# Four-layer transformer forward pass with three attentions and one convolution-pooling mixer

A Trainium2 kernel in raw Bass, and a series of changes to it. Each change is traced through the code, then its result is given.

The kernel streams weight chunks through a ring of three `raw` slots filled by the sync queue. The scalar engine copies each chunk into `whi`, the vector engine forms the remainder `wlo`, and the tensor engine sums the hi and lo products in PSUM. Projections of kind F use `bank[c % RING]`, projections that end in the residual `h` use the banks that `tbank` names, and the first attention passes transposed probabilities and outputs through `bank[6]` and value products through `bank[7]`. GpSimd computes the normalisation factors and the pooling sums. Every engine runs its own unrolled program, and only counted semaphores such as `w_hi`, `w_lo`, `w_used`, `copied`, `x_lo`, `mix_lo` and `probT_ok` order one engine against another.

## The inputs

The reference program's inputs, by name, type and shape:

~~~text
x: float32 [1, 256, 1024]
p: float32 [2, 1, 256, 256]
norm_mix: float32 [2, 1024]
norm_ffn: float32 [2, 1024]
norm_ple: float32 [2, 1024]
norm_final: float32 [1024]
da_w_qkv: float32 [1, 1024, 3072]
da_w_o: float32 [1, 1024, 1024]
da_lambda_q1: float32 [1, 64]
da_lambda_k1: float32 [1, 64]
da_lambda_q2: float32 [1, 64]
da_lambda_k2: float32 [1, 64]
da_subln: float32 [1, 128]
na_w_qkv: float32 [1, 1024, 3072]
na_b_qkv: float32 [1, 3072]
na_rpb: float32 [1, 16, 15, 31]
na_w_o: float32 [1, 1024, 1024]
ffn_w_gate: float32 [2, 1024, 2816]
ffn_w_up: float32 [2, 1024, 2816]
ffn_w_down: float32 [2, 2816, 1024]
ple_w_proj: float32 [2, 256, 1024]
ple_w_gate: float32 [2, 1024, 1024]
mix_norm_g_2: float32 [2, 1024]
ffn_norm_g_2: float32 [2, 1024]
final_norm_g_2: float32 [1024]
ev_w_in_2: float32 [1, 1024, 2048]
ev_conv_w_2: float32 [1, 3, 512]
ev_pool_w_2: float32 [1, 4, 128, 128]
ev_pool_scale_2: float32 [1, 512]
ev_w_out_2: float32 [1, 1024, 1024]
od_w_in_2: float32 [1, 1024, 3080]
od_b_f_2: float32 [1, 8]
od_w_out_2: float32 [1, 1024, 1024]
rel_bias_2: float32 [32, 8]
ffn_w_in_2: float32 [2, 1024, 5632]
ffn_conv_w_2: float32 [2, 3, 2816]
ffn_conv_b_2: float32 [2, 2816]
ffn_w_out_2: float32 [2, 2816, 1024]
~~~

## The kernel

This version passes the check below. Parts that the changes do not touch are left out, as marked.

~~~python
from contextlib import ExitStack
import numpy as np
import concourse.bass as bass
from concourse import mybir
F32 = mybir.dt.float32
F32R = mybir.dt.float32r
ALU = mybir.AluOpType
ACT = mybir.ActivationFunctionType
X = mybir.AxisListType.X
P = 128
D = 1024
S = 256
KT = D // P
TT = S // P
FFN = 2816
FT = FFN // P
HEADS = 16
PAIRS = HEADS // 2
DH = 64
GRID_W = 64
LAM_INIT = 0.2
MASKED = -1e30
RING = 3
CHUNK = KT * 256
NORM_EPS = 1e-6
SUBLN_EPS = 1e-5
COL_BQK, COL_EVCONV, COL_PSCALE = 0, 16, 28
COL_CONV = (32, 32 + 3 * FT)
COL_CONVB = (32 + 6 * FT, 32 + 7 * FT)
COL_SUBLN = 32 + 8 * FT
COL_BF = COL_SUBLN + 1
NCOLS = COL_BF + 1
C_ID, C_DIST, C_COLM, C_CAUS, C_SEL, NCONST = 0, 128, 640, 704, 1088, 1104
# ... lines 34 to 50 left out
PLAN, START, TINDEX, NCHUNKS = make_plan()
COUNT = {name: n for name, _, n in PLAN}
NORMS = ("mix0", "ffn0", "ple0", "mix1", "ffn1", "ple1", "mid", "mix2", "ffn2", "mix3", "ffn3",
         "final")
NORM = {name: n for n, name in enumerate(NORMS)}
XNORM = {name: n for n, name in enumerate(m for m in NORMS if m != "mid")}
UNITS = 2 * PAIRS
SC_BASE = (0, UNITS, 2 * UNITS)
TR_BASE = (0, PAIRS, PAIRS + UNITS)
MIX_BASE = {"wo0": 0, "wo1": 8, "evout": 16, "wo3": 18}
ATTENTIONS = (("qk0", "wo0"), ("qk1", "wo1"), ("qk3", "wo3"))
STEPS = 2 * (8 + 4)
COPY_BASE = {"qk0": 0, "qk1": 8, "ev": 16, "qk3": 24}
def mixer_kernel(nc, w, small, cols, consts, evconst, out):
    with ExitStack() as ctx:
        def sb(name, shape, dt=F32, c=ctx):
            return c.enter_context(nc.sbuf_tensor(name, shape, dt))
        def sem(name):
            return ctx.enter_context(nc.semaphore(name))
# ... lines 70 to 98 left out
        ctx.enter_context(nc.sbuf_tensor("bias_region", [P, HEADS * 6 * GRID_W], F32))
# ... lines 100 to 126 left out
        ctx.enter_context(nc.sbuf_tensor("mix_region", [P, region], F32))
        bank = [ctx.enter_context(nc.psum_tensor(f"bank{b}", [P, 512], F32)) for b in range(8)]
# ... lines 129 to 196 left out
        rpb_dram = nc.dram_tensor("rpb_scratch", [GRID_W, HEADS * 15 * 31], F32,
                                  kind="Internal").ap()
        t5_dram = nc.dram_tensor("t5_scratch", [P, 8, 384], F32, kind="Internal").ap()
# ... lines 200 to 203 left out
        def pcol(i):
            return col[:, i:i + 1]
        def slot8(t, c):
            return t[:, c % RING, :].rearrange("p (k n) -> p k n", k=KT)
        def slot2(t, c):
            return t[:, c % RING, :].rearrange("p (k n) -> p k n", k=2)
        def tbank(t, n, proj=False):
            return bank[(0 if proj else 4) + 2 * t + n]
        def chunk_sources(name, i):
            W = w[name]
            if name[:3] == "ffn":
                first, second = W
                r = [m[:, P * i:P * (i + 1)].rearrange("(k p) n -> p k n", p=P)
                     for m in (first, second)]
                return r
            if dict((n, k) for n, k, _ in PLAN)[name] == "F":
                if name[:2] == "qk":
                    col0 = P * qk_tile(i)
                else:
                    col0 = 256 * (EV_ORDER[i] if name == "ev" else i)
                r = W[:, col0:col0 + 256].rearrange("(k p) n -> p k n", p=P)
                return [r[:, 0:4, :], r[:, 4:8, :]]
            r = W[256 * i:256 * (i + 1), :].rearrange("(k p) n -> p k n", p=P)
            return [r[:, 0:1, :], r[:, 1:2, :]]
        EV_ORDER = (6, 7, 2, 3, 4, 5, 0, 1)
        def qk_tile(i):
            return 8 * (i % 2) + 2 * (i // 2)
        block = ctx.enter_context(nc.Block())
        @block.sync
        def _(sp):
            for t in range(TT):
                sp.dma_start(h[:, t, :], w["x"][t * P:(t + 1) * P, :]).then_inc(x_in, 16)
            for name, kind, n in PLAN:
                for i in range(n):
# ... lines 238 to 241 left out
                    if name[:3] == "ffn":
                        dst = [slot8(raw, c)[:, :, P * a:P * (a + 1)] for a in range(2)]
                    elif kind == "F":
                        dst = [slot8(raw, c)[:, 4 * a:4 * (a + 1), :] for a in range(2)]
                    else:
                        dst = [slot2(raw, c)[:, a:a + 1, :] for a in range(2)]
                    for a in range(2):
                        sp.dma_start(dst[a], src[a]).then_inc(w_in[c % RING], 16)
            for t in range(TT):
                sp.wait_ge(hn_ok, 4 * XNORM["final"] + 2 * t + 2)
# ... lines 252 to 254 left out
        def _(gp):
            steps = [0]
            def link(ins):
                steps[0] += 1
                ins.then_inc(g_step, 1)
                gp.wait_ge(g_step, steps[0])
            gp.dma_start(cst[:], consts).then_inc(const_in, 16)
            gp.dma_start(col[:], cols).then_inc(const_in, 16)
            def load_gamma(n):
                gp.dma_start(gam[:, n % 2, :], w["gammas"][n].partition_broadcast(P)
                             ).then_inc(gam_in[n % 2], 16)
            def load_p(layer):
                gp.dma_start(praw[:], w["p"][layer].rearrange("(k p) t -> p k t", p=P)
                             ).then_inc(p_in, 16)
# ... lines 269 to 300 left out
            for layer in range(2):
                rstd(NORM[f"mix{layer}"])
                if layer == 0:
# ... lines 304 to 308 left out
                    load_neighbourhood()
                    for j in range(PAIRS):
                        gp.wait_ge(o_sq, j + 1)
                        link(nc.gpsimd.tensor_scalar(ostat[:, 1, j, :], ostat[:, 0, j, :],
# ... lines 313 to 321 left out
                if layer == 0:
                    gp.wait_ge(w_used, START["proj0"] + 1)
                    load_p(1)
            rstd(NORM["mid"])
            rstd(NORM["mix2"])
            gp.wait_ge(w_used, START["gate1"] + COUNT["gate1"])
            gp.dma_start(onehot[:], w["onehot"]).then_inc(t5_in, 16)
            gp.dma_start(relb[:], w["rel_bias"]).then_inc(t5_in, 16)
            gp.dma_start(pw[:], w["pool_w"].rearrange("g c d -> c g d")).then_inc(ev_in, 16)
            gp.dma_start(icnt[:], evconst).then_inc(ev_in, 16)
            link(nc.gpsimd.memset(pool[:, :, :, 0:16], 0.0))
            gp.wait_ge(copied, COPY_BASE["ev"] + 2)
            at = 0
            for level in range(4):
                n, to = 1 << level, 2 if at == 1 else 1
                link(nc.gpsimd.tensor_tensor(pool[:, to, level:4, 16:16 + S],
                                             pool[:, at, level:4, 16:16 + S],
                                             pool[:, at, level:4, 16 - n:16 - n + S], ALU.add))
                at = to
            gp.wait_ge(ev_in, 32)
            for g in range(4):
                to = 1 if g % 2 == 0 else 2
                link(nc.gpsimd.tensor_tensor(pool[:, to, g, 16:16 + S], pool[:, to, g, 16:16 + S],
                                             icnt[:, g, :], ALU.mult))
                nc.gpsimd.tensor_tensor(pool[:, to, g, 16:16 + S], pool[:, to, g, 16:16 + S],
                                        pool[:, 0, g, 16:16 + S], ALU.subtract).then_inc(pool_ok, 1)
            gp.wait_ge(t5_sb, 1)
            gp.dma_start(t5_dram.rearrange("q h m -> h q m"),
# ... lines 350 to 368 left out
        def _(ac):
            steps = [0]
            def link(ins):
                steps[0] += 1
                ins.then_inc(a_step, 1)
                ac.wait_ge(a_step, steps[0])
            def split(c):
                if c >= NCHUNKS:
                    return
                ac.wait_ge(w_in[c % RING], 32 * (c // RING + 1))
                if c >= RING:
                    ac.wait_ge(w_used, c - RING + 1)
                nc.scalar.copy(whi[:, c % RING, :], raw[:, c % RING, :]).then_inc(w_hi, 1)
            def split_p(layer):
                ac.wait_ge(p_in, 16 * (layer + 1))
                if layer:
                    ac.wait_ge(w_used, START["proj0"] + 1)
                nc.scalar.copy(phi[:], praw[:]).then_inc(p_hi, 1)
            def norm(name, late):
                n = NORM[name]
                for t in range(TT):
                    if n == 0:
                        ac.wait_ge(x_in, 32)
                    else:
                        ac.wait_ge(h_ok, 4 * (n - 1) + 2 * t + 2)
                    nc.scalar.activation(hn[:, t, :], h[:, t, :], ACT.Square,
                                         accum_out=tiny[:, t:t + 1]).then_inc(ssq, 1)
                for c in late:
                    split(c)
                if name in ("mid", "final"):
                    return
                for t in range(TT):
                    for i in range(2):
                        ac.wait_ge(tr_x, 4 * XNORM[name] + 2 * t + i + 1)
                        nc.scalar.copy(xhi[:, 4 * i:4 * i + 4, t * P:(t + 1) * P],
                                       bank[4 + 2 * t + i][:].rearrange("p (k q) -> p k q", k=4)
                                       ).then_inc(x_hi, 1)
            def copy_out(name, i):
                c = START[name] + i
                src = bank[c % RING]
                ac.wait_ge(w_used, c + 1)
                if name == "qk1":
                    if i == 0:
                        ac.wait_ge(cst_ok, 1)
                    for f in range(2):
                        to = qk_tile(i) + f
                        ins = nc.scalar.activation(qkT[:, to, :], src[:, f * S:(f + 1) * S],
                                                   ACT.Identity, bias=pcol(COL_BQK + to),
                                                   scale=0.125 if i % 2 == 0 else 1.0)
                    ins.then_inc(copied, 1)
                elif name == "ev":
                    e = EV_ORDER[i]
                    if e < 6:
                        dst = z[:, 2 * e:2 * e + 2, :]
                    else:
                        dst = pool[:, 0, 2 * e - 12:2 * e - 10, 16:16 + S]
                    ins = nc.scalar.copy(dst, src[:].rearrange("p (f t) -> p f t", f=2))
                    ins.then_inc(copied, 1)
                else:
                    dst = qkT[:, qk_tile(i):qk_tile(i) + 2, :].rearrange("p f t -> p (f t)")
                    nc.scalar.activation(dst, src[:], ACT.Copy, scale=0.125 if i % 2 == 0 else 1.0
                                         ).then_inc(copied, 1)
            def t_splits(name, skip=1):
                for i in range(COUNT[name] - skip):
                    split(START[name] + i + RING)
            def attention(a):
                base, units = SC_BASE[a], UNITS
                def exps(u):
                    ac.wait_ge(max_ok, base + u + 1)
                    for t in range(TT):
                        off, n = span(a, t)
                        ins = nc.scalar.activation(prob[:, u % 4, off:off + n],
                                                   prob[:, u % 4, off:off + n], ACT.Exp,
                                                   bias=nmax[:, u, t:t + 1],
                                                   accum_out=sums[:, u, t:t + 1])
                    ins.then_inc(exp_ok, 1)
                def take_T(u):
                    k = TR_BASE[a] + u
                    ac.wait_ge(prob_tr, k + 1)
                    if k >= 2:
                        ac.wait_ge(pv_out, k - 1)
                    n = 512 if a < 2 else 384
                    nc.scalar.copy(probT[:, k % 2, 0:n], bank[6][:, 0:n]).then_inc(probT_ok, 1)
                def square_o(j):
                    ac.wait_ge(pv_out, j + 1)
                    for t in range(TT):
                        ins = nc.scalar.activation(osq[:, t, :], bank[7][:, t * P:(t + 1) * P],
                                                   ACT.Square, accum_out=ostat[:, 0, j, t:t + 1])
                    ins.then_inc(o_sq, 1)
                def take_o(j):
                    if a == 0:
                        if j == 0:
                            ac.wait_ge(cst_ok, 1)
                        ac.wait_ge(o_tr, j + 1)
                        nc.scalar.activation(ohi[a][:, j, :], bank[6][:, 0:S], ACT.Copy,
                                             scale=pcol(COL_SUBLN)).then_inc(mix_hi, 1)
                    else:
                        ac.wait_ge(pv_out, TR_BASE[a] + 2 * j + 2)
                        nc.scalar.copy(ohi[a][:, j, :], bank[7][:, 0:S]).then_inc(mix_hi, 1)
                qk = ATTENTIONS[a][0]
                for s in range(STEPS):
                    u = s - 4
                    if a == 0:
                        if s % 2 == 0 and s >= 8:
                            take_o((s - 8) // 2)
                        if s % 2 == 1 and 7 <= s < 23:
                            take_T((s - 7) // 2)
                    else:
                        if s % 2 == 1 and s >= 7 and (s - 7) // 2 < PAIRS:
                            take_o((s - 7) // 2)
                        if 1 <= u < units + 1:
                            take_T(u - 1)
                    if 0 <= u < units:
                        exps(u)
                    if a == 0 and s % 2 == 1 and 7 <= s < 23:
                        square_o((s - 7) // 2)
                    if s % 2 == 1:
                        if s < 16:
                            copy_out(qk, s // 2)
                        if s < STEPS - 1:
                            split(START[qk] + s // 2 + RING)
            def ffn(layer):
                name = f"ffn{layer}"
                conv = layer >= 2
                c0, base = START[name], FT * layer
                def hi(j):
                    ac.wait_ge(mul_ok, base + j + 1)
                    nc.scalar.copy(hidhi[:, j, :], mul[:, j % 3, :]).then_inc(hid_hi, 1)
                for j in range(FT):
                    b = bank[(c0 + j) % RING]
                    ac.wait_ge(w_used, c0 + j + 1)
                    if j >= 3:
                        ac.wait_ge(mul_ok, base + j - 2)
                    if conv:
                        o = COL_CONV[layer - 2] + 3 * j
# ... lines 504 to 506 left out
                        if j:
                            hi(j - 1)
                        ac.wait_ge(conv_ok, FT * (layer - 2) + j + 1)
                        nc.scalar.activation(act[:, j % 3, :], act[:, j % 3, :], ACT.Silu
                                             ).then_inc(silu_ok, 1)
# ... lines 512 to 518 left out
            norm("mix0", list(range(RING)))
            ac.wait_ge(lam_sum, 2)
            nc.scalar.activation(tiny[:, 58:60], tiny[:, 56:58], ACT.Exp).then_inc(lam_exp, 1)
            split_p(0)
            for layer in range(2):
# ... lines 524 to 534 left out
                for t in range(TT):
                    if t == 0:
                        ac.wait_ge(t0_out, TINDEX[f"gate{layer}"] + 1)
                    else:
                        ac.wait_ge(w_used, START[f"gate{layer}"] + 4)
                    for n in range(2):
                        nc.scalar.activation(hn[:, t, n * 512:(n + 1) * 512], tbank(t, n)[:],
# ... lines 542 to 544 left out
            for i in range(8):
                copy_out("ev", i)
                split(START["ev"] + i + RING)
            ac.wait_ge(ya_ok, 1)
            nc.scalar.copy(xhi[:, 0:4, :], ya[:]).then_inc(mix_hi, 1)
            ac.wait_ge(pool_out, 4)
            for g in range(4):
                ins = nc.scalar.activation(xhi[:, 4 + g, :], bank[4 + g][:, 0:S], ACT.Copy,
                                           scale=pcol(COL_PSCALE + g))
            ins.then_inc(mix_hi, 1)
            t_splits("evout")
            norm("ffn2", [START["evout"] + 3 + RING])
            ffn(2)
            t_splits("down2")
            norm("mix3", [START["down2"] + FT // 2 - 1 + RING])
            cf = START["f3"]
            split(cf + RING)
            fb = bank[cf % RING][:, 0:S]
            link(nc.scalar.activation(osb_f(prob)[0], fb, ACT.Abs, bias=pcol(COL_BF)))
            link(nc.scalar.activation(osb_f(prob)[0], osb_f(prob)[0], ACT.Exp, scale=-1.0))
            nc.scalar.activation(osb_f(prob)[0], osb_f(prob)[0], ACT.Ln, bias=1.0
                                 ).then_inc(f_log, 1)
            t_splits("v3", 0)
            attention(2)
            norm("ffn3", [START["wo3"] + 3 + RING])
            ffn(3)
            t_splits("down3", 0)
            norm("final", [])
        @block.vector
        def _(ve):
            steps = [0]
            def link(ins):
                steps[0] += 1
                ins.then_inc(d_step, 1)
                ve.wait_ge(d_step, steps[0])
            def split(c):
                if c >= NCHUNKS:
                    return
                ve.wait_ge(w_hi, c + 1)
                nc.vector.tensor_tensor(wlo[:, c % RING, :], raw[:, c % RING, :],
                                        whi[:, c % RING, :].bitcast(F32), ALU.subtract
                                        ).then_inc(w_lo, 1)
# ... lines 587 to 590 left out
            def norm(name, late, early=()):
                n = NORM[name]
                for t in range(TT):
                    ve.wait_ge(gam_in[n % 2], 16 * (n // 2 + 1))
                    ve.wait_ge(rstd_ok, 2 * n + t + 1)
                    to = h if name == "mid" else hn
                    for i in range(2):
                        half_row = slice(i * 512, (i + 1) * 512)
                        nc.vector.scalar_tensor_tensor(
                            out=to[:, t, half_row], in0=h[:, t, half_row],
                            scalar=tiny[:, 4 + t:5 + t], in1=gam[:, n % 2, half_row],
                            op0=ALU.mult, op1=ALU.mult
                        ).then_inc(h_ok if name == "mid" else hn_ok, 1)
                for c in early:
                    split(c)
                if name not in ("mid", "final"):
                    for t in range(TT):
                        for i in range(2):
                            ve.wait_ge(x_hi, 4 * XNORM[name] + 2 * t + i + 1)
                            lo_of(xlo, xhi, t, i, None).then_inc(x_lo, 1)
                for c in late:
                    split(c)
# ... lines 613 to 620 left out
            def t_ready(name, t):
                if t == 0:
                    ve.wait_ge(t0_out, TINDEX[name] + 1)
                else:
                    ve.wait_ge(w_used, START[name] + COUNT[name])
            def t_splits(name, skip=1):
                for i in range(COUNT[name] - skip):
                    split(START[name] + i + RING)
            def update(name, proj=False):
                for t in range(TT):
                    t_ready(name, t)
                    for n in range(2):
                        hs = h[:, t, n * 512:(n + 1) * 512]
                        nc.vector.tensor_tensor(hs, tbank(t, n, proj)[:], hs, ALU.add
                                                ).then_inc(h_ok, 1)
            def take_v(name):
                for t in range(TT):
                    t_ready(name, t)
                    for n in range(2):
                        to = v[:, t, n * 512:(n + 1) * 512]
                        if name == "v1":
                            ve.wait_ge(vbias_in, 16)
                            ins = nc.vector.tensor_tensor(to, tbank(t, n)[:],
                                                          vbias[:, n * 512:(n + 1) * 512], ALU.add)
                        else:
                            ins = nc.vector.tensor_copy(to, tbank(t, n)[:])
                        ins.then_inc(v_ok, 1)
            def attention(a):
                base, units = SC_BASE[a], UNITS
                def bias_max(u):
                    ve.wait_ge(sc_out, base + u + 1)
                    if a == 0:
                        if u >= 4:
                            ve.wait_ge(prob_tr, (u - 4) // 2 + 1)
                    elif u >= 4:
                        ve.wait_ge(prob_tr, TR_BASE[a] + u - 3)
                    b, pr = bank[4 + u % 2], prob[:, u % 4, :]
                    if a == 0:
                        link_free(nc.vector.scalar_tensor_tensor(
                            out=pr, in0=dist, scalar=-(2.0 ** -(u // 2 + 1)), in1=b[:],
                            op0=ALU.mult, op1=ALU.add), base + u)
                    elif a == 1:
                        if u == 0:
                            ve.wait_ge(nab_ok, 1)
                        nc.vector.tensor_tensor(pr[:, 0:S], b[:, 0:S], nab[:, u, P:P + S], ALU.add)
                        link_free(nc.vector.tensor_tensor(pr[:, S:2 * S], b[:, S:2 * S],
                                                          nab[:, u, 0:S], ALU.add), base + u)
                    else:
                        if u == 8:
                            ve.wait_ge(t5_ok, 1)
                        bias = causal if u < 8 else t5b[:, u - 8, :]
                        link_free(nc.vector.tensor_tensor(pr[:, 0:384], b[:, 0:384], bias, ALU.add),
                                  base + u)
                    if a < 2:
                        ins = nc.vector.tensor_reduce(nmax[:, u, :],
                                                      pr.rearrange("p (t k) -> p t k", t=TT),
                                                      X, ALU.max, negate=True)
                    else:
                        for t in range(TT):
                            off, n = span(a, t)
                            ins = nc.vector.tensor_reduce(nmax[:, u, t:t + 1], pr[:, off:off + n],
                                                          X, ALU.max, negate=True)
                    ins.then_inc(max_ok, 1)
                def link_free(ins, k):
                    ins.then_inc(sc_free, 1)
                    ve.wait_ge(sc_free, k + 1)
                def normalise(u):
# ... lines 688 to 708 left out
                    ins.then_inc(prob_ok, 1)
                def norm_o(j):
                    ve.wait_ge(o_rstd, j + 1)
                    if j:
                        ve.wait_ge(o_tr, j)
                    for t in range(TT):
                        ins = nc.vector.tensor_scalar(onrm[:, t, :], bank[7][:, t * P:(t + 1) * P],
                                                      ostat[:, 2, j, t:t + 1], None, ALU.mult)
                    ins.then_inc(o_norm, 1)
                def lo_out(j):
                    ve.wait_ge(mix_hi, MIX_BASE[ATTENTIONS[a][1]] + j + 1)
                    if a == 0:
                        ins = nc.vector.scalar_tensor_tensor(
                            out=olo[a][:, j, :], in0=bank[6][:, 0:S], scalar=pcol(COL_SUBLN),
                            in1=ohi[a][:, j, :].bitcast(F32), op0=ALU.mult, op1=ALU.subtract)
                    else:
                        ins = nc.vector.tensor_tensor(olo[a][:, j, :], bank[7][:, 0:S],
                                                      ohi[a][:, j, :].bitcast(F32), ALU.subtract)
                    ins.then_inc(mix_lo, 1)
                if a == 0:
                    ve.wait_ge(lam_exp, 1)
                    link(nc.vector.tensor_tensor(tiny[:, 61:62], tiny[:, 59:60], tiny[:, 58:59],
                                                 ALU.subtract))
                    link(nc.vector.tensor_scalar(tiny[:, 60:61], tiny[:, 61:62], -LAM_INIT, None,
                                                 ALU.add))
                for s in range(STEPS):
                    u = s - 4
                    if a > 0 and s % 2 == 1 and s >= 7 and (s - 7) // 2 < PAIRS:
                        lo_out((s - 7) // 2)
                    if 0 <= u < units:
                        bias_max(u)
                    if a == 0:
                        if s % 2 == 0 and s >= 8:
                            lo_out((s - 8) // 2)
                        if s % 2 == 1 and 7 <= s < 23:
                            norm_o((s - 7) // 2)
                    if s % 2 == 0 and s >= 2:
                        split(START[ATTENTIONS[a][0]] + s // 2 - 1 + RING)
                    if 0 <= u < units:
                        normalise(u)
            def ffn(layer):
                name = f"ffn{layer}"
# ... lines 751 to 789 left out
            for layer in range(2):
                qk, vn, wo = f"qk{layer}", f"v{layer}", f"wo{layer}"
                t_splits(vn)
                take_v(vn)
                split(START[vn] + 3 + RING)
                attention(layer)
                update(wo, proj=True)
# ... lines 797 to 808 left out
                        g = hn[:, t, n * 512:(n + 1) * 512]
                        link(nc.vector.tensor_tensor(g, tbank(t, n, True)[:], g, ALU.mult))
                        hs = h[:, t, n * 512:(n + 1) * 512]
                        nc.vector.tensor_tensor(hs, g, hs, ALU.add).then_inc(h_ok, 1)
                norm("mix1" if layer == 0 else "mid", [START[f"gate{layer}"] + 3 + RING])
            norm("mix2", [])
            for i in range(6):
                split(START["ev"] + i + RING)
            ve.wait_ge(copied, COPY_BASE["ev"] + 6)
            link(nc.vector.tensor_tensor(cval[:], z[:, 4:8, :], z[:, 8:12, :], ALU.mult))
            for tap in range(3):
                for i in range(4):
                    wc = pcol(COL_EVCONV + 3 * i + 2 - tap)
# ... lines 822 to 824 left out
                    else:
                        ins = nc.vector.scalar_tensor_tensor(
                            out=ya[:, i, tap:S], in0=cval[:, i, 0:S - tap], scalar=wc,
                            in1=ya[:, i, tap:S], op0=ALU.mult, op1=ALU.add)
                    if i == 3:
                        link(ins)
            for i in (6, 7):
                split(START["ev"] + i + RING)
            ve.wait_ge(copied, COPY_BASE["ev"] + 8)
            nc.vector.tensor_tensor(ya[:], ya[:], z[:, 0:4, :], ALU.mult).then_inc(ya_ok, 1)
            ve.wait_ge(t5_row, 1)
            nc.vector.tensor_copy(t5row[:], bank[3][0:8, 0:384]).then_inc(t5_sb, 1)
            ve.wait_ge(mix_hi, MIX_BASE["evout"] + 1)
            nc.vector.tensor_tensor(xlo[:, 0:4, :], ya[:], xhi[:, 0:4, :].bitcast(F32),
                                    ALU.subtract).then_inc(mix_lo, 1)
            ve.wait_ge(mix_hi, MIX_BASE["evout"] + 2)
            for g in range(4):
                ins = nc.vector.scalar_tensor_tensor(
                    out=xlo[:, 4 + g, :], in0=bank[4 + g][:, 0:S], scalar=pcol(COL_PSCALE + g),
                    in1=xhi[:, 4 + g, :].bitcast(F32), op0=ALU.mult, op1=ALU.subtract)
            ins.then_inc(mix_lo, 1)
            t_splits("evout")
            update("evout")
            norm("ffn2", [START["evout"] + 3 + RING])
            ffn(2)
            t_splits("down2")
            update("down2")
            norm("mix3", [START["down2"] + FT // 2 - 1 + RING])
            cf = START["f3"]
            split(cf + RING)
            ve.wait_ge(f_log, 1)
            lg, mn = osb_f(prob)
            link(nc.vector.tensor_scalar(mn, bank[cf % RING][:, 0:S], pcol(COL_BF), 0.0, ALU.add,
                                         ALU.min))
            link(nc.vector.tensor_tensor(mn, mn, lg, ALU.subtract))
            ones = prob[:, 2, 0:S]
            link(nc.vector.memset(ones, 1.0))
            link(nc.vector.tensor_tensor_scan(lg, ones, mn, 0.0, ALU.mult, ALU.add))
            ve.wait_ge(f_base, 2)
            nc.vector.tensor_copy(fmov[0:8, :, :], lg[0:8, :].unsqueeze(1).to_broadcast([8, 8, S])
                                  ).then_inc(f_ok, 1)
            nc.vector.tensor_copy(fstat[32:40, :, :],
                                  lg[32:40, :].unsqueeze(1).to_broadcast([8, 8, S])
                                  ).then_inc(f_ok, 1)
            t_splits("v3")
            take_v("v3")
            split(START["v3"] + 3 + RING)
            attention(2)
            update("wo3", proj=True)
            norm("ffn3", [START["wo3"] + 3 + RING])
            ffn(3)
# ... lines 876 to 879 left out
        def _(pe):
            mm = nc.tensor.matmul
            def norm(name):
                n = XNORM[name]
                for t in range(TT):
                    if n == 0:
                        pe.wait_ge(const_in, 32)
                    for i in range(2):
                        pe.wait_ge(hn_ok, 4 * n + 2 * t + i + 1)
                        for k in range(4 * i, 4 * i + 4):
                            ins = nc.tensor.transpose(
                                bank[4 + 2 * t + i][:, (k % 4) * P:(k % 4 + 1) * P],
                                hn[:, t, k * P:(k + 1) * P], ident)
                        ins.then_inc(tr_x, 1)
            def x_ready(name, t, i):
                pe.wait_ge(x_lo, 4 * XNORM[name] + 2 * t + i + 1)
            def f_tile(name, i, f, last, norm_name=None):
                c = START[name] + i
                hi, lo = slot8(whi, c), slot8(wlo, c)
# ... lines 899 to 906 left out
                if last:
                    ins.then_inc(w_used, 1)
            def f_chunk(name, i, norm_name=None):
                for f in range(2):
                    f_tile(name, i, f, f == 1, norm_name if f == 0 else None)
            def t_piece(name, i, t, ah, al, proj=False):
                c, n_chunks = START[name] + i, COUNT[name]
                hi, lo = slot2(whi, c), slot2(wlo, c)
                pe.wait_ge(w_lo, c + 1)
                ts = slice(t * P, (t + 1) * P)
                for kk in range(2):
                    k = 2 * i + kk
                    first, last = i == 0 and kk == 0, i == n_chunks - 1 and kk == 1
                    for n in range(2):
                        mm(tbank(t, n, proj)[:], ah[:, k, ts], hi[:, kk, n * 512:(n + 1) * 512],
                           start=first, stop=False)
                    for n in range(2):
                        mm(tbank(t, n, proj)[:], ah[:, k, ts], lo[:, kk, n * 512:(n + 1) * 512],
                           start=False, stop=False)
                    for n in range(2):
                        ins = mm(tbank(t, n, proj)[:], al[:, k, ts],
                                 hi[:, kk, n * 512:(n + 1) * 512], start=False, stop=last)
                if t == TT - 1:
                    ins.then_inc(w_used, 1)
                elif i == n_chunks - 1:
                    ins.then_inc(t0_out, 1)
            def t_op(name, ah, al, ready=None, proj=False):
# ... lines 934 to 936 left out
                    for t in range(TT):
                        t_piece(name, i, t, ah, al, proj)
            def t_op_normed(name, norm_name):
                for i in range(0, COUNT[name], 2):
                    for t in range(TT):
                        for k in range(2):
                            x_ready(norm_name, t, 1)
                            t_piece(name, i + k, t, xhi, xlo)
            def f_copied(name, norm_name):
                for i in range(COUNT[name]):
                    if i >= RING:
                        pe.wait_ge(copied, COPY_BASE[name] + i - RING + 1)
                    f_chunk(name, i, norm_name if i == 0 else None)
            def ffn(layer, norm_name):
                for j in range(FT):
                    if j >= RING:
                        pe.wait_ge(mul_ok, FT * layer + j - RING + 1)
                    f_chunk(f"ffn{layer}", j, norm_name if j == 0 else None)
            def down(layer):
                def ready(i):
                    pe.wait_ge(hid_lo, FT * layer + 2 * i + 2)
                t_op(f"down{layer}", hidhi, hidlo, ready)
            def attention(a):
                base, units = SC_BASE[a], UNITS
                qk, wo = ATTENTIONS[a]
                def scores(u):
                    j, m = u // 2, u % 2
                    rows = slice(DH * m, DH * (m + 1))
                    if u % 4 == 0:
                        pe.wait_ge(copied, COPY_BASE[qk] + 2 * (u // 4) + 2)
                    if u >= 2:
                        pe.wait_ge(sc_free, base + u - 1)
                    for t in range(TT):
                        off, n = span(a, t)
                        forget = a == 2 and u < 8
                        ts = slice(t * P, (t + 1) * P)
                        dst = bank[4 + u % 2][:, off:off + n]
                        ins = mm(dst, qkT[rows, j, ts], qkT[rows, 8 + j, 0:n], start=True,
                                 stop=not forget)
                        if forget:
                            ins = mm(dst, fstat[:, u, ts], fmov[:, u, 0:n], start=False, stop=True)
                    ins.then_inc(sc_out, 1)
                def transposes(u):
                    k = TR_BASE[a] + u
                    pe.wait_ge(prob_ok, k + 1)
                    if k >= 1:
                        pe.wait_ge(probT_ok, k)
                    if a == 0 and u >= 1:
                        pe.wait_ge(mix_lo, u)
                    src = prob[:, (2 * u if a == 0 else u) % 4, :]
                    for kt in range(TT):
                        for t in range(TT):
                            off, n = span(a, t)
                            if kt * P >= n:
                                continue
                            ins = nc.tensor.transpose(bank[6][:, tcol(a, kt, t):
                                                              tcol(a, kt, t) + P],
                                                      src[:, off + kt * P:off + (kt + 1) * P],
                                                      ident)
                    ins.then_inc(prob_tr, 1)
                def times_v(u):
                    k = TR_BASE[a] + u
                    pe.wait_ge(probT_ok, k + 1)
                    pt, b = probT[:, k % 2, :], bank[7]
                    if a == 0:
                        if u:
                            pe.wait_ge(o_norm, u)
                        for t in range(TT):
                            for kt in range(TT):
                                ins = mm(b[:, t * P:(t + 1) * P],
                                         pt[:, tcol(a, kt, t):tcol(a, kt, t) + P],
                                         v[:, kt, u * P:(u + 1) * P], start=(kt == 0),
                                         stop=(kt == TT - 1))
                    else:
                        j, m = u // 2, u % 2
                        if j and m == 0:
                            pe.wait_ge(mix_lo, MIX_BASE[wo] + j)
                        rows = slice(DH * m, DH * (m + 1))
                        for kt in range(TT):
                            q0 = P if a == 2 and kt == 1 else 0
                            ins = mm(b[rows, q0:S], v[:, kt, u * DH:(u + 1) * DH],
                                     pt[:, tcol(a, kt, q0 // P):tcol(a, kt, 1) + P],
                                     start=(kt == 0), stop=(kt == TT - 1))
                    ins.then_inc(pv_out, 1)
                def o_transposes(j):
                    pe.wait_ge(o_norm, j + 1)
                    pe.wait_ge(probT_ok, j + 1)
                    for t in range(TT):
                        ins = nc.tensor.transpose(bank[6][:, t * P:(t + 1) * P], onrm[:, t, :],
                                                  ident)
                    ins.then_inc(o_tr, 1)
                for s in range(STEPS):
                    u = s - 4
                    if s == 4:
                        pe.wait_ge(v_ok, 4 * (a + 1))
                        if a == 2:
                            pe.wait_ge(f_ok, 2)
                    if 0 <= u < units:
                        scores(u)
                    if a == 0:
                        if s % 2 == 0 and s >= 8:
                            o_transposes((s - 8) // 2)
                        if s % 2 == 1 and 7 <= s < 23:
                            times_v((s - 7) // 2)
                    elif 1 <= u < units + 1:
                        transposes(u - 1)
                    if s < 16:
                        if s % 2 == 0 and s // 2 >= RING:
                            pe.wait_ge(copied, COPY_BASE[qk] + s // 2 - RING + 1)
                        f_tile(qk, s // 2, s % 2, s % 2 == 1)
                    else:
                        i = (s - 16) // 2
                        if s == 16:
                            pe.wait_ge(copied, COPY_BASE[qk] + 8)
                        pe.wait_ge(mix_lo, MIX_BASE[wo] + 2 * i + 2)
                        t_piece(wo, i, s % 2, ohi[a], olo[a], proj=True)
                    if a == 0:
                        if s % 2 == 0 and 6 <= s < 22:
                            transposes((s - 6) // 2)
                    elif 1 <= u < units + 1:
                        times_v(u - 1)
            for layer in range(2):
                norm(f"mix{layer}")
                t_op_normed(f"v{layer}", f"mix{layer}")
                attention(layer)
# ... lines 1062 to 1069 left out
            norm("mix2")
            f_copied("ev", "mix2")
            pe.wait_ge(t5_in, 32)
            mm(bank[3][0:8, 0:384], relb[:], onehot[:], start=True, stop=True).then_inc(t5_row, 1)
            for g in range(4):
                pe.wait_ge(pool_ok, g + 1)
                if g == 0:
                    pe.wait_ge(ev_in, 32)
                mm(bank[4 + g][:, 0:S], pw[:, g, :], pool[:, 1 if g % 2 == 0 else 2, g, 16:16 + S],
                   start=True, stop=True).then_inc(pool_out, 1)
            pe.wait_ge(mix_lo, MIX_BASE["evout"] + 2)
            t_op("evout", xhi, xlo)
            norm("ffn2")
# ... lines 1083 to 1093 left out
def span(a, t):
    return (t * S, S) if a < 2 else ((0, P) if t == 0 else (P, S))
def tcol(a, kt, t):
    return kt * S + t * P if a < 2 or kt == 0 else S
def osb_f(prob):
    return prob[:, 0, 0:S], prob[:, 1, 0:S]
def constants():
# ... lines 1101 to 1109 left out
    c[:, C_COLM:C_COLM + GRID_W] = np.where(np.tile(inside, (2, 1)), 0.0, MASKED)
# ... lines 1111 to 1123 left out
def by_tile(a):
    a = a.reshape(a.shape[0] // P, P, -1)
    return a.transpose(1, 0, 2).reshape(P, -1)
def kernel(**inputs):
# ... lines 1128 to 1167 left out
    w = {k: nc.dram_tensor(f"in_{k}", a.shape, mybir.dt.from_np(a.dtype),
                           kind="ExternalInput").ap() for k, a in arrays.items()}
    out = nc.dram_tensor("out", (S, D), F32, kind="ExternalOutput").ap()
# ... lines 1171 to 1187 left out
~~~

## The check

Each version is built for the chip and then run in the instruction-level simulator with its race detector on. The run must end, and the outputs must be finite and agree with the reference within bounds. A version can fail by a data race (a PSUM bank conflict among them), a semaphore race, a deadlock, NaN or inf, wrong values, a read of memory that it has not written, or a refusal by the build. The simulator fills memory that was never written with NaN and refuses most reads of bytes that still belong to an earlier tile.

## Change 1, to the kernel above

This one passes the check and is taken as given; a later change starts from it.

~~~diff
--- before.py
+++ after.py
@@ -812,7 +812,7 @@
                         nc.vector.tensor_tensor(hs, g, hs, ALU.add).then_inc(h_ok, 1)
                 norm("mix1" if layer == 0 else "mid", [START[f"gate{layer}"] + 3 + RING])
             norm("mix2", [])
-            for i in range(6):
+            for i in range(8):
                 split(START["ev"] + i + RING)
             ve.wait_ge(copied, COPY_BASE["ev"] + 6)
             link(nc.vector.tensor_tensor(cval[:], z[:, 4:8, :], z[:, 8:12, :], ALU.mult))
@@ -828,9 +828,6 @@
                             in1=ya[:, i, tap:S], op0=ALU.mult, op1=ALU.add)
                     if i == 3:
                         link(ins)
-            for i in (6, 7):
-                split(START["ev"] + i + RING)
-            ve.wait_ge(copied, COPY_BASE["ev"] + 8)
             nc.vector.tensor_tensor(ya[:], ya[:], z[:, 0:4, :], ALU.mult).then_inc(ya_ok, 1)
             ve.wait_ge(t5_row, 1)
             nc.vector.tensor_copy(t5row[:], bank[3][0:8, 0:384]).then_inc(t5_sb, 1)
~~~

## Change 2, on top of change 1

~~~diff
--- before.py
+++ after.py
@@ -217,15 +217,11 @@
                      for m in (first, second)]
                 return r
             if dict((n, k) for n, k, _ in PLAN)[name] == "F":
-                if name[:2] == "qk":
-                    col0 = P * qk_tile(i)
-                else:
-                    col0 = 256 * (EV_ORDER[i] if name == "ev" else i)
+                col0 = P * qk_tile(i) if name[:2] == "qk" else 256 * i
                 r = W[:, col0:col0 + 256].rearrange("(k p) n -> p k n", p=P)
                 return [r[:, 0:4, :], r[:, 4:8, :]]
             r = W[256 * i:256 * (i + 1), :].rearrange("(k p) n -> p k n", p=P)
             return [r[:, 0:1, :], r[:, 1:2, :]]
-        EV_ORDER = (6, 7, 2, 3, 4, 5, 0, 1)
         def qk_tile(i):
             return 8 * (i % 2) + 2 * (i // 2)
         block = ctx.enter_context(nc.Block())
@@ -330,7 +326,7 @@
             gp.dma_start(pw[:], w["pool_w"].rearrange("g c d -> c g d")).then_inc(ev_in, 16)
             gp.dma_start(icnt[:], evconst).then_inc(ev_in, 16)
             link(nc.gpsimd.memset(pool[:, :, :, 0:16], 0.0))
-            gp.wait_ge(copied, COPY_BASE["ev"] + 2)
+            gp.wait_ge(copied, COPY_BASE["ev"] + 8)
             at = 0
             for level in range(4):
                 n, to = 1 << level, 2 if at == 1 else 1
@@ -417,11 +413,10 @@
                                                    scale=0.125 if i % 2 == 0 else 1.0)
                     ins.then_inc(copied, 1)
                 elif name == "ev":
-                    e = EV_ORDER[i]
-                    if e < 6:
-                        dst = z[:, 2 * e:2 * e + 2, :]
-                    else:
-                        dst = pool[:, 0, 2 * e - 12:2 * e - 10, 16:16 + S]
+                    if i < 6:
+                        dst = z[:, 2 * i:2 * i + 2, :]
+                    else:
+                        dst = pool[:, 0, 2 * i - 12:2 * i - 10, 16:16 + S]
                     ins = nc.scalar.copy(dst, src[:].rearrange("p (f t) -> p f t", f=2))
                     ins.then_inc(copied, 1)
                 else:
@@ -558,12 +553,13 @@
             t_splits("down2")
             norm("mix3", [START["down2"] + FT // 2 - 1 + RING])
             cf = START["f3"]
-            split(cf + RING)
+            ac.wait_ge(w_used, cf + 1)
             fb = bank[cf % RING][:, 0:S]
             link(nc.scalar.activation(osb_f(prob)[0], fb, ACT.Abs, bias=pcol(COL_BF)))
             link(nc.scalar.activation(osb_f(prob)[0], osb_f(prob)[0], ACT.Exp, scale=-1.0))
             nc.scalar.activation(osb_f(prob)[0], osb_f(prob)[0], ACT.Ln, bias=1.0
                                  ).then_inc(f_log, 1)
+            split(cf + RING)
             t_splits("v3", 0)
             attention(2)
             norm("ffn3", [START["wo3"] + 3 + RING])
@@ -847,9 +843,8 @@
             t_splits("down2")
             update("down2")
             norm("mix3", [START["down2"] + FT // 2 - 1 + RING])
+            ve.wait_ge(f_log, 1)
             cf = START["f3"]
-            split(cf + RING)
-            ve.wait_ge(f_log, 1)
             lg, mn = osb_f(prob)
             link(nc.vector.tensor_scalar(mn, bank[cf % RING][:, 0:S], pcol(COL_BF), 0.0, ALU.add,
                                          ALU.min))
@@ -863,6 +858,7 @@
             nc.vector.tensor_copy(fstat[32:40, :, :],
                                   lg[32:40, :].unsqueeze(1).to_broadcast([8, 8, S])
                                   ).then_inc(f_ok, 1)
+            split(cf + RING)
             t_splits("v3")
             take_v("v3")
             split(START["v3"] + 3 + RING)
~~~

The `ev` chunks are taken in natural column order with a later `copied` wait on GpSimd, and both `split(cf + RING)` calls move behind the `f3` computation. Two things are to be checked: whether every reader of `z` and `pool` waits for the `copied` count covering its chunks, and whether `bank[cf % RING]` is complete when `ACT.Abs` reads it and stays intact through the vector engine's read.

Chunk `i` now loads columns from `256 * i`, and `copy_out` puts it in `z[:, 2 * i:2 * i + 2, :]` for `i` below 6 and in pool groups 0 to 3 for 6 and 7, so columns and slot share one index. `copied` reaches 16 + `i` + 1 per chunk. The vector engine waits for 22 before `cval` reads chunks 2 to 5, and its later multiply reads chunks 0 and 1, counts 17 and 18. GpSimd waits for 24, which covers 6 and 7. Each reader is covered.

`ac.wait_ge(w_used, cf + 1)` is the threshold `c - RING + 1` that `split(cf + RING)` applied, and the increment sits on the chunk's last matmul, so `ACT.Abs` sees a complete bank. The vector read follows `f_log`. The `v3` pieces write banks 4 to 7. The next writer of `bank[cf % RING]` is chunk `cf + 6`, the second of `qk3`, whose `wlo` is split on the vector queue behind that read. Chunk `cf` itself needs only splits made by `norm("mix3", ...)` or sooner, so no circle arises through `f_log`.

Verdict: it passes the check.

Result: the version passed the check.

## Change 3, on top of change 2

~~~diff
--- before.py
+++ after.py
@@ -464,10 +464,14 @@
                 for s in range(STEPS):
                     u = s - 4
                     if a == 0:
-                        if s % 2 == 0 and s >= 8:
-                            take_o((s - 8) // 2)
                         if s % 2 == 1 and 7 <= s < 23:
-                            take_T((s - 7) // 2)
+                            square_o((s - 7) // 2)
+                        if s % 2 == 0 and 10 <= s:
+                            take_o((s - 10) // 2)
+                        if s % 2 == 0 and 6 <= s < 22:
+                            take_T((s - 6) // 2)
+                        if s == 23:
+                            take_o(7)
                     else:
                         if s % 2 == 1 and s >= 7 and (s - 7) // 2 < PAIRS:
                             take_o((s - 7) // 2)
@@ -475,8 +479,6 @@
                             take_T(u - 1)
                     if 0 <= u < units:
                         exps(u)
-                    if a == 0 and s % 2 == 1 and 7 <= s < 23:
-                        square_o((s - 7) // 2)
                     if s % 2 == 1:
                         if s < 16:
                             copy_out(qk, s // 2)
@@ -729,15 +731,17 @@
                                                  ALU.add))
                 for s in range(STEPS):
                     u = s - 4
-                    if a > 0 and s % 2 == 1 and s >= 7 and (s - 7) // 2 < PAIRS:
+                    if a == 0:
+                        if s % 2 == 1 and 7 <= s < 23:
+                            norm_o((s - 7) // 2)
+                        if s % 2 == 0 and 10 <= s:
+                            lo_out((s - 10) // 2)
+                        if s == 23:
+                            lo_out(7)
+                    elif s % 2 == 1 and s >= 7 and (s - 7) // 2 < PAIRS:
                         lo_out((s - 7) // 2)
                     if 0 <= u < units:
                         bias_max(u)
-                    if a == 0:
-                        if s % 2 == 0 and s >= 8:
-                            lo_out((s - 8) // 2)
-                        if s % 2 == 1 and 7 <= s < 23:
-                            norm_o((s - 7) // 2)
                     if s % 2 == 0 and s >= 2:
                         split(START[ATTENTIONS[a][0]] + s // 2 - 1 + RING)
                     if 0 <= u < units:
@@ -933,7 +937,10 @@
                 for i in range(0, COUNT[name], 2):
                     for t in range(TT):
                         for k in range(2):
-                            x_ready(norm_name, t, 1)
+                            if i == 0:
+                                x_ready(norm_name, t, 0)
+                            else:
+                                x_ready(norm_name, t, 1)
                             t_piece(name, i + k, t, xhi, xlo)
             def f_copied(name, norm_name):
                 for i in range(COUNT[name]):
@@ -974,8 +981,8 @@
                     pe.wait_ge(prob_ok, k + 1)
                     if k >= 1:
                         pe.wait_ge(probT_ok, k)
-                    if a == 0 and u >= 1:
-                        pe.wait_ge(mix_lo, u)
+                    if a == 0 and u >= 2:
+                        pe.wait_ge(mix_lo, u - 1)
                     src = prob[:, (2 * u if a == 0 else u) % 4, :]
                     for kt in range(TT):
                         for t in range(TT):
@@ -1013,7 +1020,9 @@
                     ins.then_inc(pv_out, 1)
                 def o_transposes(j):
                     pe.wait_ge(o_norm, j + 1)
-                    pe.wait_ge(probT_ok, j + 1)
+                    pe.wait_ge(probT_ok, min(j + 2, PAIRS))
+                    if j:
+                        pe.wait_ge(mix_lo, j)
                     for t in range(TT):
                         ins = nc.tensor.transpose(bank[6][:, t * P:(t + 1) * P], onrm[:, t, :],
                                                   ident)
@@ -1027,10 +1036,12 @@
                     if 0 <= u < units:
                         scores(u)
                     if a == 0:
-                        if s % 2 == 0 and s >= 8:
-                            o_transposes((s - 8) // 2)
-                        if s % 2 == 1 and 7 <= s < 23:
-                            times_v((s - 7) // 2)
+                        if s % 2 == 0 and 6 <= s < 22:
+                            transposes((s - 6) // 2)
+                        if s % 2 == 1 and 9 <= s < 23:
+                            o_transposes((s - 9) // 2)
+                        if s == 22:
+                            o_transposes(7)
                     elif 1 <= u < units + 1:
                         transposes(u - 1)
                     if s < 16:
@@ -1045,7 +1056,7 @@
                         t_piece(wo, i, s % 2, ohi[a], olo[a], proj=True)
                     if a == 0:
                         if s % 2 == 0 and 6 <= s < 22:
-                            transposes((s - 6) // 2)
+                            times_v((s - 6) // 2)
                     elif 1 <= u < units + 1:
                         times_v(u - 1)
             for layer in range(2):
~~~

The first attention's transposes, value products and output steps are rescheduled on three engines, and `t_op_normed` waits for half 0 of `x_lo` at `i == 0`. Two things are to be checked: whether `bank[6]` passes between `transposes` and `o_transposes` only after its readers finish, and whether every bank that `t_piece` writes through `tbank` has been fully read when the `x_ready` wait passes.

On the tensor engine `bank[6]` takes `transposes` 0 and 1, then `o_transposes(0)`, `transposes(2)` and so on, ending with `o_transposes` 6 and 7. `transposes(u)` waits `probT_ok` at `u`, which is `take_T(u - 1)`, and from `u` 2 `mix_lo` at `u - 1`, which is `lo_out(u - 2)` after `take_o(u - 2)`. `o_transposes(j)` waits for `take_T(j + 1)`, or `take_T(7)` at the end, and for `lo_out(j - 1)`. This bank changes hands safely.

`norm("mix0")` transposes half `i` of row tile `t` into `bank[4 + 2 * t + i]`, and the scalar engine copies bank 4, then bank 5, for `t` 0. `x_ready(norm_name, 0, 0)` asks for `x_lo` 1, which follows `x_hi` 1, the copy of bank 4 alone. The first `t_piece` uses only half 0 of `xhi`, yet its loop over `n` writes `tbank(0, 0)` and `tbank(0, 1)`, banks 4 and 5. Its `w_lo` wait leads back to scalar `split(0)`, which precedes both copies. In layer 1 the vector engine's one late split in `norm("mix1", ...)` is `START["gate0"] + 3 + RING`, the third chunk of `v1`, so there too the first piece's `wlo` is made before the copies. Nothing orders the matmul into bank 5 after the scalar read of it, so the two accesses race and can collide on the chip.

Verdict: it fails with a data race.

Result: the version failed with a data race.

~~~text
PsumBankConflict: PSUM bank conflict (core 0): PE WRITE(bank5) and the earlier Activation READ(bank5) both use PSUM bank 5, partitions 0-31, and nothing orders them: the earlier instruction is Activation instruction #7 and engine PE is only synchronized with Activation instructions through #6. Two engines may not access one 2048-byte PSUM bank within the same 32-partition quadrant at the same time, reads included and whether or not their bytes overlap (here partitions 0-127 on Activation and 0-127 on PE): the bank is one single-ported RAM per partition and the hardware does not arbitrate. On trn2 the NEFF runs to completion and NRT reports TRAINIUM_NC_ERROR_TYPE_PSUM_COLLISION (NRT_EXEC_COMPLETED_WITH_ERR, code 1004), a colliding read can return corrupted data and a colliding Activation or DVE write is mostly dropped; measured for every pairing of a PE write, an Activation read or write and a DVE read or write in one block, clean across quadrants and across banks. Order the two with a semaphore wait, or put them on different banks. (neuron-cc's scheduler fences such pairs, in a pass concourse does not run; Tile serializes the accesses to each PSUM bank.)
[cut]
~~~

## Change 4, on top of change 2

~~~diff
--- before.py
+++ after.py
@@ -217,11 +217,15 @@
                      for m in (first, second)]
                 return r
             if dict((n, k) for n, k, _ in PLAN)[name] == "F":
-                col0 = P * qk_tile(i) if name[:2] == "qk" else 256 * i
+                if name[:2] == "qk":
+                    col0 = P * qk_tile(i)
+                else:
+                    col0 = 256 * (EV_ORDER[i] if name == "ev" else i)
                 r = W[:, col0:col0 + 256].rearrange("(k p) n -> p k n", p=P)
                 return [r[:, 0:4, :], r[:, 4:8, :]]
             r = W[256 * i:256 * (i + 1), :].rearrange("(k p) n -> p k n", p=P)
             return [r[:, 0:1, :], r[:, 1:2, :]]
+        EV_ORDER = (6, 7, 2, 3, 4, 5, 0, 1)
         def qk_tile(i):
             return 8 * (i % 2) + 2 * (i // 2)
         block = ctx.enter_context(nc.Block())
@@ -464,10 +468,14 @@
                 for s in range(STEPS):
                     u = s - 4
                     if a == 0:
-                        if s % 2 == 0 and s >= 8:
-                            take_o((s - 8) // 2)
                         if s % 2 == 1 and 7 <= s < 23:
-                            take_T((s - 7) // 2)
+                            square_o((s - 7) // 2)
+                        if s % 2 == 0 and 10 <= s:
+                            take_o((s - 10) // 2)
+                        if s % 2 == 0 and 6 <= s < 22:
+                            take_T((s - 6) // 2)
+                        if s == 23:
+                            take_o(7)
                     else:
                         if s % 2 == 1 and s >= 7 and (s - 7) // 2 < PAIRS:
                             take_o((s - 7) // 2)
@@ -475,8 +483,6 @@
                             take_T(u - 1)
                     if 0 <= u < units:
                         exps(u)
-                    if a == 0 and s % 2 == 1 and 7 <= s < 23:
-                        square_o((s - 7) // 2)
                     if s % 2 == 1:
                         if s < 16:
                             copy_out(qk, s // 2)
@@ -729,15 +735,17 @@
                                                  ALU.add))
                 for s in range(STEPS):
                     u = s - 4
-                    if a > 0 and s % 2 == 1 and s >= 7 and (s - 7) // 2 < PAIRS:
+                    if a == 0:
+                        if s % 2 == 1 and 7 <= s < 23:
+                            norm_o((s - 7) // 2)
+                        if s % 2 == 0 and 10 <= s:
+                            lo_out((s - 10) // 2)
+                        if s == 23:
+                            lo_out(7)
+                    elif s % 2 == 1 and s >= 7 and (s - 7) // 2 < PAIRS:
                         lo_out((s - 7) // 2)
                     if 0 <= u < units:
                         bias_max(u)
-                    if a == 0:
-                        if s % 2 == 0 and s >= 8:
-                            lo_out((s - 8) // 2)
-                        if s % 2 == 1 and 7 <= s < 23:
-                            norm_o((s - 7) // 2)
                     if s % 2 == 0 and s >= 2:
                         split(START[ATTENTIONS[a][0]] + s // 2 - 1 + RING)
                     if 0 <= u < units:
@@ -974,8 +982,8 @@
                     pe.wait_ge(prob_ok, k + 1)
                     if k >= 1:
                         pe.wait_ge(probT_ok, k)
-                    if a == 0 and u >= 1:
-                        pe.wait_ge(mix_lo, u)
+                    if a == 0 and u >= 2:
+                        pe.wait_ge(mix_lo, u - 1)
                     src = prob[:, (2 * u if a == 0 else u) % 4, :]
                     for kt in range(TT):
                         for t in range(TT):
@@ -1013,7 +1021,9 @@
                     ins.then_inc(pv_out, 1)
                 def o_transposes(j):
                     pe.wait_ge(o_norm, j + 1)
-                    pe.wait_ge(probT_ok, j + 1)
+                    pe.wait_ge(probT_ok, min(j + 2, PAIRS))
+                    if j:
+                        pe.wait_ge(mix_lo, j)
                     for t in range(TT):
                         ins = nc.tensor.transpose(bank[6][:, t * P:(t + 1) * P], onrm[:, t, :],
                                                   ident)
@@ -1027,10 +1037,12 @@
                     if 0 <= u < units:
                         scores(u)
                     if a == 0:
-                        if s % 2 == 0 and s >= 8:
-                            o_transposes((s - 8) // 2)
-                        if s % 2 == 1 and 7 <= s < 23:
-                            times_v((s - 7) // 2)
+                        if s % 2 == 0 and 6 <= s < 22:
+                            transposes((s - 6) // 2)
+                        if s % 2 == 1 and 9 <= s < 23:
+                            o_transposes((s - 9) // 2)
+                        if s == 22:
+                            o_transposes(7)
                     elif 1 <= u < units + 1:
                         transposes(u - 1)
                     if s < 16:
@@ -1045,7 +1057,7 @@
                         t_piece(wo, i, s % 2, ohi[a], olo[a], proj=True)
                     if a == 0:
                         if s % 2 == 0 and 6 <= s < 22:
-                            transposes((s - 6) // 2)
+                            times_v((s - 6) // 2)
                     elif 1 <= u < units + 1:
                         times_v(u - 1)
             for layer in range(2):
~~~

`EV_ORDER` returns in `chunk_sources` for the `ev` weight columns, and the first attention's transposes, value products and output steps are rescheduled on three engines. Two things are to be checked: whether the columns loaded for each `ev` chunk match the `z` or `pool` slot `copy_out` gives it, and whether `probT_ok` and `mix_lo` protect `bank[6]` between `transposes` and `o_transposes`.

`chunk_sources` takes `col0` from `256 * (EV_ORDER[i] if name == "ev" else i)`, so chunks 0 and 1 load columns from 1536 and 1792, and chunks 6 and 7 load from 0 and 256. `copy_out` still places by `i`: chunks 0 and 1 go to `z[:, 0:4, :]` and chunks 6 and 7 to `pool[:, 0, ...]`. In the version it starts from, chunk `i` carried columns `256 * i` into that same slot. Now `z[:, 0:4, :]` holds the pooling columns and `pool` holds the multiplier columns; only chunks 2 to 5 agree. The waits for `copied` at 22 and 24 still cover the readers, so the data is finished and finite but exchanged. The product into `ya` and the GpSimd running sums both use the wrong operand.

For `bank[6]`, `transposes(u)` waits for `take_T(u - 1)` through `probT_ok` and, from `u` 2, for `lo_out(u - 2)` through `mix_lo`. `o_transposes(j)` waits for `probT_ok` at `min(j + 2, PAIRS)` and `mix_lo` at `j`. That hand-over holds. The exchanged columns reach `evout` and the output with wrong values.

Verdict: it gives wrong values.

Result: the version gave wrong values.

~~~text
output 0 (1, 256, 1024): relative error 6.267e-01 (under 2e-2 is asked for); farthest at (0, 70, 873): 1.535618543624878 for -1.4276313781738281
~~~
